# A change to a kernel

A Trainium2 kernel in Tile for eight cores. Each change is traced through the code before it is run; then its result is given, and at the end why.

## The inputs

From the reference program:

~~~python
D_MODEL = 2048
BATCH = 1
SEQ = 512
DEPTH = 1
CHUNK = 64
Q_BLOCK = 128
SB_HEADS = 8
SB_HEAD_DIM = 128
SB_WIDTH = SB_HEADS * SB_HEAD_DIM
SGU_GROUPS = 8
SGU_GROUP_DIM = 128
SGU_WIDTH = SGU_GROUPS * SGU_GROUP_DIM
SGU_LEN = 128
D_FF = 4 * D_MODEL
IN_COLS = 3 * SB_WIDTH + 2 * SGU_WIDTH + 2 * D_MODEL
EPS = 1e-6
kernel_name = "hybrid_stickbreak_sgu_block"
_drawn_inputs = setup_float32
def setup_float32(seed: int = 0) -> dict:
    key = jax.random.key(0)
    ks = jax.random.split(key, 16)
    f32 = jnp.float32
    nrm = lambda k, shape, s: jax.random.normal(k, shape, f32) * s
    return {
        "x": nrm(ks[0], (BATCH, SEQ, D_MODEL), 1.0),
        "g_mix": 1.0 + nrm(ks[1], (DEPTH, D_MODEL), 0.05),
        "w_in": nrm(ks[2], (DEPTH, D_MODEL, IN_COLS), D_MODEL ** -0.5),
        "g_q": 1.0 + nrm(ks[3], (DEPTH, SB_HEADS, SB_HEAD_DIM), 0.05),
        "g_k": 1.0 + nrm(ks[4], (DEPTH, SB_HEADS, SB_HEAD_DIM), 0.05),
        "sgu_ln_g": 1.0 + nrm(ks[5], (DEPTH, SGU_WIDTH), 0.05),
        "sgu_ln_b": nrm(ks[6], (DEPTH, SGU_WIDTH), 0.02),
        "w_spatial": nrm(ks[7], (DEPTH, SGU_GROUPS, SGU_LEN, SGU_LEN), SGU_LEN ** -0.5),
        "b_spatial": 1.0 + nrm(ks[8], (DEPTH, SGU_GROUPS, SGU_LEN), 0.05),
        "w_oa": nrm(ks[9], (DEPTH, SB_WIDTH, D_MODEL), SB_WIDTH ** -0.5),
        "w_ob": nrm(ks[10], (DEPTH, SGU_WIDTH, D_MODEL), SGU_WIDTH ** -0.5),
        "w_out": nrm(ks[11], (DEPTH, D_MODEL, D_MODEL), D_MODEL ** -0.5),
        "g_ff": 1.0 + nrm(ks[12], (DEPTH, D_MODEL), 0.05),
        "w_ff1": nrm(ks[13], (DEPTH, D_MODEL, D_FF), D_MODEL ** -0.5),
        "w_ff2": nrm(ks[14], (DEPTH, D_FF, D_MODEL), D_FF ** -0.5),
    }
def setup_float32(seed=0):
    import zlib
    import numpy as np
    out = dict(_drawn_inputs(seed))
    spreads = {}
    factors = {'g_q': 7.947, 'g_k': 7.617, 'sgu_ln_g': 3.799, 'sgu_ln_b': 8.0, 'b_spatial': 3.626}
    for name, (base, spread) in spreads.items():
        noise = np.random.default_rng([zlib.crc32(name.encode()), seed]).standard_normal(out[name].shape)
        drawn = base * np.exp(spread * noise) if base else spread * noise
        out[name] = __import__('jax').numpy.asarray(drawn.astype(out[name].dtype))
    for name, factor in factors.items():
        out[name] = (out[name] * factor).astype(out[name].dtype)
    return out
def setup_inputs():
    return {k: jnp.asarray(v).astype(jnp.bfloat16) for k, v in setup_float32(0).items()}
~~~

## The kernel

This version passes the check below.

~~~python
import concourse.bass as bass
from concourse import mybir
BF = mybir.dt.bfloat16
F32 = mybir.dt.float32
ALU = mybir.AluOpType
ACT = mybir.ActivationFunctionType
CORES = ("core_a", "core_b", "hbm")
GROUPS = [list(range(8))]
EPS = 1e-6
NEG = -30000.0
def input_shard_spec():
    return {
        "x": (None, None, CORES),
        "g_mix": (None, CORES),
        "g_q": (None, CORES, None),
        "g_k": (None, CORES, None),
        "sgu_ln_g": (None, CORES),
        "sgu_ln_b": (None, CORES),
        "w_spatial": (None, CORES, None, None),
        "b_spatial": (None, CORES, None),
        "w_oa": (None, None, CORES),
        "w_ob": (None, None, CORES),
        "w_out": (None, None, CORES),
        "g_ff": (None, CORES),
        "w_ff1": (None, None, CORES),
        "w_ff2": (None, None, CORES),
    }
def kernel(tc, ins, outs):
    nc = tc.nc
    PE, V, S, G, SP = nc.tensor, nc.vector, nc.scalar, nc.gpsimd, nc.sync
    out = outs[0]
    x = ins["x"]
    ET = mybir.EngineType
    DEP = mybir.DependencyInfo(mybir.DependencyClass.Sync, mybir.DependencyReason.DATA)
    with (
        tc.sbuf_pool(name="const", bufs=1) as cp,
        tc.sbuf_pool(name="acts", bufs=1) as ap_,
        tc.sbuf_pool(name="tmp", bufs=4) as tp,
        tc.psum_pool(name="mm", bufs=4) as mmp,
        tc.psum_pool(name="zz", bufs=2) as zzp,
        tc.psum_pool(name="sm", bufs=2) as smp,
        tc.manual_schedule(engines={ET.PE, ET.Activation, ET.DVE, ET.SP}),
    ):
        last = {}
        T = {}
        waiting = []
        def defer(n, fn):
            waiting.append([n, fn])
        def MM(*a, **k):
            last["pe"] = PE.matmul(*a, **k)
            for w in waiting:
                w[0] -= 1
            while waiting and waiting[0][0] <= 0:
                waiting.pop(0)[1]()
        def TR(*a):
            last["pe"] = PE.transpose(*a)
        def mm(dt=F32, shape=None):
            return mmp.tile(shape or [128, 512], dt, name="mm", tag="mm")
        def sm(shape, dt=F32):
            return smp.tile(shape, dt, name="sm", tag="sm")
        def A(i, shape, name):
            return ap_.tile(shape, BF, name=name, tag=f"A{i}")
        xo = ap_.tile([128, 4, 256], BF, name="xo")
        xr = x[0].rearrange("(t p) c -> p t c", p=128)
        S.dma_start(out=xo[:, 0:1], in_=xr[:, 0:1])
        S.dma_start(out=xo[:, 1:4], in_=xr[:, 1:4])
        pid = SP.partition_id()
        w_in = ins["w_in"]
        sp_loads = []
        def load_win(tile, c0, col, n, halves=(0, 1)):
            for kh in halves:
                d = SP.dma_start(
                    out=tile[:, kh * 8:(kh + 1) * 8, c0:c0 + n],
                    in_=w_in[0, kh * 1024:(kh + 1) * 1024, bass.ds(pid * n + col, n)].rearrange("(k p) c -> p k c", p=128),
                )
                sp_loads.append(d)
        pc = cp.tile([128, 2], BF, name="pc")
        S.dma_start(out=pc[:], in_=ins["g_mix"][0, :].rearrange("(k p) -> p k", p=128))
        S.preload_act_table_set("gelu_and_others")
        cols = cp.tile([128, 6], BF, name="cols")
        zer = cp.tile([128, 512], BF, name="zer")
        onesf = cp.tile([128, 128], F32, name="onesf")
        V.memset(onesf[:], 1.0)
        V.memset(zer[:], 0.0)
        identf = cp.tile([128, 128], F32, name="identf")
        G.affine_select(out=identf[:], in_=onesf[:], compare_op=ALU.is_equal, fill=0.0, base=0, pattern=[[-1, 128]], channel_multiplier=1)
        ident = cp.tile([128, 128], BF, name="ident")
        id_op = V.tensor_copy(ident[:], identf[:])
        mhalf = cp.tile([128, 4], F32, name="mhalf")
        V.memset(mhalf[:], -0.5)
        w_ga = A(4, [128, 16, 256], "w_ga")
        w_vv = A(5, [128, 16, 256], "w_vv")
        w_qk = A(6, [128, 16, 256], "w_qk")
        w_gb = A(7, [128, 16, 256], "w_gb")
        w_u = ap_.tile([128, 16, 128], BF, name="w_u", tag="G0")
        def load_ga(k0, k1):
            return SP.dma_start(
                out=w_ga[:, k0:k1, :],
                in_=w_in[0, k0 * 128:k1 * 128, bass.ds(pid * 256 + 5120, 256)].rearrange("(k p) c -> p k c", p=128),
            )
        load_ga(0, 8)
        load_ga(8, 14)
        def load_rest():
            first = len(sp_loads)
            load_win(w_qk, 0, 0, 128)
            load_win(w_qk, 128, 1024, 128)
            for kh in range(2):
                load_win(w_vv, 0, 2048, 128, (kh,))
                load_win(w_vv, 128, 4096, 128, (kh,))
            load_win(w_u, 0, 3072, 128)
            load_win(w_gb, 0, 7168, 256)
            tc.add_manual_dep(sp_loads[first].ins, last["pe"].ins.name, DEP, reason="the x exchange goes first")
        wsp = cp.tile([128, 128], BF, name="wsp")
        rows = cp.tile([128, 128], BF, name="rows")
        def load_small(after, pairs):
            for d_, s_ in pairs:
                d = S.dma_start(out=d_, in_=s_)
                tc.add_manual_dep(d.ins, after.ins.name, DEP, reason="the x exchange goes first")
        spatial_loads = (
            (wsp[:], ins["w_spatial"][0, 0, :, :]),
            (rows[:], ins["b_spatial"][0, 0, :].partition_broadcast(128)),
        )
        col_loads = (
            (cols[:, 0:1], ins["g_q"][0, :, :].rearrange("o p -> p o")),
            (cols[:, 1:2], ins["g_k"][0, :, :].rearrange("o p -> p o")),
            (cols[:, 2:3], ins["sgu_ln_g"][:, :].rearrange("o p -> p o")),
            (cols[:, 3:5], ins["g_ff"][0, :].rearrange("(k p) -> p k", p=128)),
            (cols[:, 5:6], ins["sgu_ln_b"][:, :].rearrange("o p -> p o")),
        )
        w_ab = ap_.tile([128, 2, 8, 256], BF, name="w_ab", tag="w_ab")
        w_ob, w_oa = w_ab[:, 0], w_ab[:, 1]
        w1 = [ap_.tile([128, 16, 256], BF, name=f"w1_{i}") for i in range(4)]
        w2 = [ap_.tile([128, 8, 2, 256], BF, name="w2_0")]
        queue = []
        def later(dst, src):
            queue.append((dst, src))
        def halves(tile, src, n):
            r = src.rearrange("(k p) c -> p k c", p=128)
            for kh in range(2):
                later(tile[:, kh * n:(kh + 1) * n, :], r[:, kh * n:(kh + 1) * n, :])
        halves(w_ob, ins["w_ob"][0], 4)
        halves(w_oa, ins["w_oa"][0], 4)
        def later_wo():
            T["w_o"] = ap_.tile([128, 16, 256], BF, name="w_o", tag="w_o")
            r_ = ins["w_out"][0].rearrange("(k p) c -> p k c", p=128)
            for kh in (1, 0):
                queue.insert(4, (T["w_o"][:, kh * 8:(kh + 1) * 8, :], r_[:, kh * 8:(kh + 1) * 8, :]))
        for i in range(4):
            halves(w1[i], ins["w_ff1"][0, :, i * 256:(i + 1) * 256], 8)
        def later_w2(i):
            for j in range(2):
                later(w2[i][:, :, j, :], ins["w_ff2"][0].rearrange("(r f j p) c -> p f j r c", r=8, f=4, j=2, p=128)[:, i, j])
        def pace(n=1):
            for _ in range(n):
                if queue:
                    dst, src = queue.pop(0)
                    d = SP.dma_start(out=dst, in_=src)
                    tc.add_manual_dep(d.ins, last["pe"].ins.name, DEP, reason="pace the weight loads")
        pc2 = cp.tile([128, 8], F32, name="pc2")
        gq = cp.tile([128, 1], F32, name="gq")
        trif = cp.tile([128, 128], F32, name="trif")
        tri = cp.tile([128, 128], BF, name="tri")
        mask = cp.tile([128, 384], BF, name="mask")
        nones = cp.tile([128, 128], BF, name="nones")
        epsc = cp.tile([128, 1], F32, name="epsc")
        nident = cp.tile([128, 128], BF, name="nident")
        onesm = cp.tile([128, 128], BF, name="onesm")
        gk, lng, gff, nlnb = pc2[:, 1:2], pc2[:, 2:3], pc2[:, 3:5], pc2[:, 6:7]
        G.affine_select(out=trif[:], in_=onesf[:], compare_op=ALU.is_ge, fill=0.0, base=0, pattern=[[-1, 128]], channel_multiplier=1)
        def warmup(warm, n):
            for _ in range(n):
                PE.matmul(warm[:], zer[:, 0:128], zer[:], start=True, stop=True)
        def more_consts():
            V.tensor_scalar(tri[:], trif[:], -1.0, None, ALU.mult)
            V.memset(mask[:, 128:256], 1.0)
            for c0 in (0, 256):
                V.tensor_scalar(mask[:, c0:c0 + 128], trif[:], -1.0, 1.0, ALU.mult, ALU.add)
            V.memset(epsc[:], EPS)
            V.memset(onesm[:], 1.0 / 128.0)
        cur = {}
        def open_group(outs_, n):
            cur["cm"] = tc.collective(replica_groups=GROUPS, shared_outs=outs_, sems=n)
            cur["cc"] = cur["cm"].__enter__()
            cur["i"] = 0
        def close_group():
            cur["cm"].__exit__(None, None, None)
        def allgather(dst, src, how="R p f -> S p R f"):
            cc, i = cur["cc"], cur["i"]
            cur["i"] += 1
            cc.remote_dma_broadcast_einops(dst, src, remote_sem=cc.sems[i], repeat=how)
            cc.wait_inc(cc.sems[i], 16, acquire=[dst])
        xT = [A(2, [128, 2, 8, 256], "xT0"), A(3, [128, 2, 8, 264], "xT1")]
        x_snd = ap_.tile([128, 1032], BF, name="x_snd", tag="xsnd")
        ssq = cp.tile([128, 4], F32, name="ssq")
        ssq_all = xT[1][:, 1, :, 256:264]
        r = cp.tile([128, 4], F32, name="r")
        rT = cp.tile([128, 512], F32, name="rT")
        def xk(h, k):
            return xT[h][:, :, k // 2, (k % 2) * 128:(k % 2) * 128 + 128]
        def xkt(tb, k):
            return xT[tb // 2][:, tb % 2, k // 2, (k % 2) * 128:(k % 2) * 128 + 128]
        def prep(tb):
            pt = mm(BF, [128, 2, 128])
            for m in range(2):
                TR(pt[:, m, :], xo[:, tb, m * 128:(m + 1) * 128], ident[:])
            d = V.tensor_tensor(x_snd[:, tb * 256:tb * 256 + 256].rearrange("p (m t) -> p m t", m=2), pt[:], pc[:].unsqueeze(2).to_broadcast([128, 2, 128]), ALU.mult)
            jk = tp.tile([128, 256], BF, name="jk0", tag="jk", bufs=2)
            S.activation(jk[:], xo[:, tb, :], ACT.Square, accum_out=ssq[:, tb:tb + 1])
            n = 256
            if tb == 3:
                n = 264
                V.tensor_copy(x_snd[:, 1024:1028], ssq[:])
                V.tensor_tensor(x_snd[:, 1028:1032], ssq[:], x_snd[:, 1024:1028], ALU.subtract)
            if tb < 2:
                for e in range(2):
                    allgather(xT[0][:, tb].rearrange("p r (m t) -> p r m t", m=2)[:, :, :, e * 64:e * 64 + 64],
                              x_snd[:, tb * 256:tb * 256 + 256].rearrange("p (m t) -> p m t", m=2)[:, :, e * 64:e * 64 + 64], "R p m t -> S p R m t")
            else:
                allgather(xT[1][:, tb - 2, :, 0:n], x_snd[:, tb * 256:tb * 256 + n])
            return d
        def stat():
            V.tensor_reduce(r[:], ssq_all.rearrange("p r (e t) -> p t r e", e=2), mybir.AxisListType.XY, ALU.add)
            V.tensor_scalar(r[:], r[:], 1.0 / 2048.0, EPS, ALU.mult, ALU.add)
            G.tensor_tensor(r[:], r[:], mhalf[:], ALU.pow)
        rd = [cp.tile([128, 2, 128], BF, name=f"rd{h}") for h in range(2)]
        def rdiag(h):
            for b in range(2):
                rc = r[:, 2 * h + b:2 * h + b + 1]
                V.tensor_scalar(rd[h][:, b], nident[:], rc, None, ALU.mult)
        def rbc(h):
            ps = sm([128, 256])
            MM(ps[:], nones[:], rd[h][:].rearrange("p a b -> p (a b)"), start=True, stop=True)
            V.tensor_copy(rT[:, hs(h)], ps[:])
        def hs(h):
            return slice(h * 256, h * 256 + 256)
        def rTb(h):
            return rT[:, hs(h)].unsqueeze(1).to_broadcast([128, 2, 256])
        def proj(ps, w, h, m):
            for k in range(16):
                MM(ps, w[:, k, m * 128:(m + 1) * 128], xk(h, k), start=(k == 0), stop=(k == 15))
        tga = ap_.tile([128, 2, 2, 256], F32, name="tga")
        tgb = ap_.tile([128, 2, 2, 256], F32, name="tgb")
        def gate_evac(ps, tg, h):
            V.tensor_tensor(tg[:, h], ps[:], rTb(h), ALU.mult)
        def gate_tanh(tg, h):
            S.activation(tg[:, h], tg[:, h], ACT.Tanh, scale=0.5)
        v_sb = ap_.tile([128, 4, 128], BF, name="v_sb")
        vg = ap_.tile([128, 4, 128], F32, name="vg")
        st = cp.tile([128, 4, 2], F32, name="st")
        def vv(tb):
            ps = mm(F32, [128, 256])
            for k in range(16):
                MM(ps[:], xkt(tb, k), w_vv[:, k, :], start=(k == 0), stop=(k == 15))
            S.mul(vg[:, tb, :], ps[:, 128:256], r[:, tb:tb + 1])
            V.tensor_scalar(v_sb[:, tb, :], ps[:, 0:128], r[:, tb:tb + 1], None, ALU.mult)
        def vgelu():
            for tb in range(4):
                S.activation(vg[:, tb, :], vg[:, tb, :], ACT.Gelu, accum_out=st[:, tb, 0:1])
                jk = tp.tile([128, 128], F32, name="jk", tag="jk", bufs=2)
                V.scalar_tensor_tensor(jk[:], vg[:, tb, :], 1.0, vg[:, tb, :], ALU.mult, ALU.mult, accum_out=st[:, tb, 1:2])
        st_all = cp.tile([128, 8, 8], F32, name="st_all")
        tot = cp.tile([128, 8], F32, name="tot")
        mom = cp.tile([128, 4], F32, name="mom")
        rstd = cp.tile([128, 4], F32, name="rstd")
        vn = ap_.tile([128, 4, 128], BF, name="vn")
        def ln_exchange():
            allgather(st_all[:], st[:].rearrange("p a b -> p (a b)"))
        def ln_stats():
            V.tensor_reduce(tot[:], st_all[:].rearrange("p r a -> p a r"), mybir.AxisListType.X, ALU.add)
            V.scalar_tensor_tensor(rstd[:], tot[:, 0:8:2], 1.0 / 1048576.0, tot[:, 0:8:2], ALU.mult, ALU.mult)
            V.scalar_tensor_tensor(rstd[:], tot[:, 1:8:2], 1.0 / 1024.0, rstd[:], ALU.mult, ALU.subtract)
            V.tensor_scalar(rstd[:], rstd[:], 0.0, EPS, ALU.max, ALU.add)
            G.tensor_tensor(rstd[:], rstd[:], mhalf[:], ALU.pow)
            V.tensor_scalar(mom[:], tot[:, 0:8:2], 1.0 / 1024.0, None, ALU.mult)
        def ln_apply():
            for tb in range(4):
                V.tensor_scalar(vn[:, tb, :], vg[:, tb, :], mom[:, tb:tb + 1], rstd[:, tb:tb + 1], ALU.subtract, ALU.mult)
        wT = cp.tile([128, 128], BF, name="wT")
        bias2 = cp.tile([128, 128], F32, name="bias2")
        def spatial_consts():
            V.tensor_copy(pc2[:, 0:6], cols[:])
            V.tensor_scalar(gq[:], pc2[:, 0:1], 128.0 ** -0.5, None, ALU.mult)
            V.tensor_scalar(nlnb, pc2[:, 5:6], -1.0, None, ALU.mult)
        def spatial_consts1():
            ps = sm([128, 128], BF)
            TR(ps[:], wsp[:], ident[:])
            V.tensor_copy(wT[:], ps[:])
            V.memset(wT[64:128, 0:64], 0.0)
        def spatial_consts2():
            ps = sm([128, 128])
            MM(ps[:], nones[:], wT[:], start=True, stop=True)
            V.scalar_tensor_tensor(bias2[:], ps[:], nlnb, rows[:], ALU.mult, ALU.add)
        qn = ap_.tile([128, 512], BF, name="qn")
        kn = ap_.tile([128, 512], BF, name="kn")
        qs = [None, None]
        sq = [None, None]
        facs = [None, None]
        def qk_evac(h, ps):
            qs[h] = tp.tile([128, 2, 256], F32, name="qs", tag="f2")
            V.tensor_tensor(qs[h][:], ps[:], rTb(h), ALU.mult)
            sq[h] = tp.tile([128, 512], BF, name="sq", tag="b1", bufs=6)
            S.activation(sq[h][:], qs[h][:].rearrange("p a b -> p (a b)"), ACT.Square)
        def qk_norm(h):
            ms = sm([128, 512])
            MM(ms[:], onesm[:], sq[h][:], start=True, stop=True)
            fac = facs[h] = tp.tile([128, 2, 256], F32, name="fac", tag="f2")
            facf = fac[:].rearrange("p a b -> p (a b)")
            S.activation(facf, ms[:], ACT.Ln, bias=epsc[:, 0:1])
            S.activation(facf, facf, ACT.Exp, scale=-0.5)
        def qk_scale(h):
            fac = facs[h]
            V.scalar_tensor_tensor(qn[:, hs(h)], qs[h][:, 0, :], gq[:, 0:1], fac[:, 0, :], ALU.mult, ALU.mult)
            V.scalar_tensor_tensor(kn[:, hs(h)], qs[h][:, 1, :], gk, fac[:, 1, :], ALU.mult, ALU.mult)
        ug = ap_.tile([128, 512], F32, name="ug")
        def uproj(h):
            ps = mm(F32, [128, 256])
            proj(ps[:], w_u, h, 0)
            V.tensor_tensor(ug[:, hs(h)], ps[:], rT[:, hs(h)], ALU.mult)
        def ugelu():
            S.activation(ug[:], ug[:], ACT.Gelu)
        o_snd = ap_.tile([128, 2, 256], BF, name="o_snd")
        s_snd = ap_.tile([128, 512], BF, name="s_snd")
        def sgu(b):
            h, e = b // 2, b % 2
            if e == 0:
                T["sg"] = sm([128, 2, 128])
            ps = T["sg"]
            MM(ps[:, e, :], vn[:, b, :], wT[:], start=True, stop=True)
            if e == 1:
                t1 = tp.tile([128, 2, 128], F32, name="t1", tag="f1", bufs=2)
                V.scalar_tensor_tensor(t1[:], ps[:], lng, bias2[:].unsqueeze(1).to_broadcast([128, 2, 128]), ALU.mult, ALU.add)
                V.tensor_tensor(s_snd[:, hs(h)], t1[:].rearrange("p a b -> p (a b)"), ug[:, hs(h)], ALU.mult)
                allgather(T["s_all"][:, h], s_snd[:, hs(h)])
        class Att:
            def __init__(self, h):
                self.h, self.nb = h, 2 * h + 2
                self.width = [512] * h + [384]
                self.hi, self.at, self.z, self.m, self.sp = [], [], [], [], []
                self.cols = []
                for sb in range(self.nb):
                    t0 = 128 if sb == self.nb - 1 else 0
                    self.cols.append((sb // 2, (sb % 2) * 256, 256 - t0, t0))
            def scores(self, p):
                h = self.h
                if h == 0:
                    zt = mm()
                else:
                    zt = zzp.tile([128, 512], F32, name="zz", tag="zz")
                self.z.append(zt)
                for sb in (2 * p, 2 * p + 1):
                    _, c0, n, t0 = self.cols[sb]
                    first = sb % 2 == 0
                    MM(zt[:, c0:c0 + n], kn[:, sb * 128:(sb + 1) * 128], qn[:, h * 256 + t0:h * 256 + 256], start=first, stop=True, skip_group_check=True)
            def soft_a(self, p):
                w, z = self.width[p], self.z[p]
                m = tp.tile([128, 512], F32, name="att_m", tag="f2")
                V.tensor_scalar(m[:, 0:w], z[:, 0:w], 30.0, None, ALU.min)
                S.activation(m[:, 0:w], m[:, 0:w], ACT.Exp)
                S.activation(m[:, 0:w], m[:, 0:w], ACT.Ln, bias=1.0)
                self.m.append(m)
            def soft_b(self, p):
                w, z, m = self.width[p], self.z[p], self.m[p]
                sp = tp.tile([128, 512], F32, name="att_sp", tag="f2")
                V.tensor_tensor(sp[:, 0:w], m[:, 0:w], z[:, 0:w], ALU.max)
                a = tp.tile([128, 512], BF, name="att_hi", tag="b1", bufs=6)
                if p == self.h:
                    V.tensor_tensor(a[:, 0:w], sp[:, 0:w], mask[:], ALU.mult)
                else:
                    V.tensor_copy(a[:, 0:w], sp[:, 0:w])
                self.hi.append(a)
                self.sp.append(sp)
            def soft_c(self, p):
                w = self.width[p]
                G.tensor_tensor(self.m[p][:, 0:w], self.sp[p][:, 0:w], self.hi[p][:, 0:w], ALU.subtract)
                if p == self.h:
                    d = self.m[p][:].rearrange("p (b c) -> p b c", b=2)[:, :, 0:128]
                    G.affine_select(out=d, in_=d, compare_op=ALU.is_ge, fill=-NEG, base=-1, pattern=[[0, 2], [1, 128]], channel_multiplier=-1)
            def sums(self):
                a = self.sm = tp.tile([128, 512], BF, name="att_sm", tag="b1", bufs=6)
                lo, hi = self.hi
                V.tensor_copy(a[:, 0:128], hi[:, 0:128])
                V.tensor_tensor(a[:, 128:256], hi[:, 128:256], hi[:, 256:384], ALU.add)
                V.tensor_tensor(a[:, 256:512], a[:, 0:256], lo[:, 256:512], ALU.add)
            def tails(self):
                nb, cols = self.nb, self.cols
                for sb in range(nb - 1, -1, -1):
                    p, c0, n, t0 = cols[sb]
                    zt = self.z[p]
                    MM(zt[:, c0:c0 + n], tri[:], self.hi[p][:, c0:c0 + n], start=False, stop=sb == nb - 1, skip_group_check=True)
                    if sb < nb - 2:
                        o_ = 256 * (nb - 3 - sb)
                        MM(zt[:, c0:c0 + n], nones[:], self.sm[:, o_:o_ + 256], start=False, stop=True, skip_group_check=True)
                    for s2 in range(sb + 1, nb) if sb >= nb - 2 else ():
                        p2, c2, n2, t2 = cols[s2]
                        d = t2 - t0
                        MM(zt[:, c0 + d:c0 + d + n2], nones[:], self.hi[p2][:, c2:c2 + n2], start=False, stop=s2 == nb - 1, skip_group_check=True)
                    if sb % 2 == 0:
                        w = self.width[p]
                        a = tp.tile([128, 512], BF, name="att_a", tag="at", bufs=2)
                        m = self.m[p]
                        V.tensor_tensor(m[:, 0:w], zt[:, 0:w], m[:, 0:w], ALU.subtract)
                        S.activation(a[:, 0:w], m[:, 0:w], ACT.Exp)
                        self.at.insert(0, a)
            def values(self):
                h = self.h
                po = sm([128, 256])
                for sb, (p, c0, n, t0) in enumerate(self.cols):
                    MM(po[:, t0:256], v_sb[:, sb, :], self.at[p][:, c0:c0 + n], start=(sb == 0), stop=(sb == self.nb - 1))
                V.tensor_copy(o_snd[:, h, :], po[:])
                allgather(T["o_all"][:, h], o_snd[:, h, :])
        m_snd = ap_.tile([128, 2, 2, 256], BF, name="m_snd")
        m_all = [None, None]
        def merge_a(h):
            pa = mm(F32, [128, 2, 256])
            for m in range(2):
                for k in range(8):
                    MM(pa[:, m, :], w_oa[:, k, m * 128:(m + 1) * 128], T["o_all"][:, h, k, :], start=(k == 0), stop=(k == 7))
            V.scalar_tensor_tensor(tga[:, h], tga[:, h], 1.0, pa[:], ALU.add, ALU.mult)
        def merge_b(h):
            for m in range(2):
                pb = mm(F32, [128, 256])
                for k in range(8):
                    MM(pb[:], w_ob[:, k, m * 128:(m + 1) * 128], T["s_all"][:, h, k, :], start=(k == 0), stop=(k == 7))
                tb_ = tp.tile([128, 256], F32, name="mb", tag="f1", bufs=2)
                V.scalar_tensor_tensor(tb_[:], tgb[:, h, m, :], 1.0, pb[:], ALU.add, ALU.mult)
                V.tensor_tensor(m_snd[:, h, m, :], tb_[:], tga[:, h, m, :], ALU.add)
                allgather(m_all[h][:, m], m_snd[:, h, m, :])
        xn = ap_.tile([128, 4, 256], BF, name="xn")
        g_all = [None, None]
        sx = cp.tile([128, 4], F32, name="sx")
        sx_all = cp.tile([128, 8, 4], F32, name="sx_all")
        rr2 = cp.tile([128, 4], F32, name="rr2")
        def wout(h):
            def send(b):
                tb = 2 * h + b
                pt = sm([128, 2, 128], BF)
                for m in range(2):
                    TR(pt[:, m, :], xn[:, tb, m * 128:(m + 1) * 128], ident[:])
                V.tensor_tensor(T["g_snd"][:, tb], pt[:], gff.unsqueeze(2).to_broadcast([128, 2, 128]), ALU.mult)
                allgather(g_all[h][:, b], T["g_snd"][:, tb].rearrange("p a b -> p (a b)"))
                if tb == 3:
                    allgather(sx_all[:], sx[:])
                    close_group()
            for b in range(2):
                tb = 2 * h + b
                ps = mm(F32, [128, 256])
                n = 0
                for m in range(2):
                    for rk in range(8):
                        MM(ps[:], m_all[h][:, m, rk, b * 128:(b + 1) * 128], T["w_o"][:, rk * 2 + m, :], start=(n == 0), stop=(n == 15))
                        n += 1
                V.scalar_tensor_tensor(xn[:, tb, :], ps[:], 0.5, xo[:, tb, :], ALU.mult, ALU.add)
                jk = tp.tile([128, 256], BF, name="jk2", tag="jk", bufs=2)
                S.activation(jk[:], xn[:, tb, :], ACT.Square, accum_out=sx[:, tb:tb + 1])
                defer(8, lambda b=b: send(b))
        def ff_scale():
            V.tensor_reduce(rr2[:], sx_all[:].rearrange("p r t -> p t r"), mybir.AxisListType.X, ALU.add)
            V.tensor_scalar(rr2[:], rr2[:], 1.0 / 2048.0, EPS, ALU.mult, ALU.add)
            V.reciprocal(rr2[:], rr2[:])
        act_tag = [[2, 3, 4, 5], [6, 7, 0, 1]]
        act_all = [None, None]
        def ff1(h):
            for fp in range(4):
                ps = mm(F32, [128, 2, 2, 128])
                for j in range(2):
                    for k in range(16):
                        MM(ps[:, j], w1[fp][:, k, j * 128:(j + 1) * 128],
                           g_all[h][:, :, k // 2, (k % 2) * 128:(k % 2) * 128 + 128], start=(k == 0), stop=(k == 15))
                if h == 0 and fp == 0:
                    for hh in range(2):
                        act_all[hh] = [A(act_tag[hh][f], [128, 8, 512], f"act{hh}{f}") for f in range(4)]
                    open_group([a[:] for hh in range(2) for a in act_all[hh]], 8)
                a = tp.tile([128, 512], BF, name="ft", tag="ft", bufs=3)
                pf = ps[:].rearrange("p a b c -> p (a b c)")
                rl = tp.tile([128, 512], F32, name="rl", tag="f2")
                S.activation(rl[:], pf, ACT.Relu)
                V.tensor_tensor(a[:], rl[:], pf, ALU.mult)
                allgather(act_all[h][fp][:], a[:])
                yield fp
        y_snd = ap_.tile([128, 4, 256], BF, name="y_snd")
        def ff2(tb):
            h, b = tb // 2, tb % 2
            if tb == 0:
                for hh in range(2):
                    full[hh] = ap_.tile([128, 2, 2048], BF, name=f"full{hh}", tag=("G0", "o_all")[hh])
                open_group([f[:] for f in full], 7)
            f = full[h][:, b, :].rearrange("p (r c) -> p r c", r=8)
            o = out[0, tb * 128:(tb + 1) * 128, :].rearrange("p (r c) -> p r c", r=8)
            for c0, c1 in (((0, 256),) if tb < 3 else ((0, 64), (64, 128), (128, 208), (208, 256))):
                ps = mm(F32, [128, c1 - c0])
                n = 0
                for fp in range(4):
                    for rk in range(8):
                        for j in range(2):
                            MM(ps[:], act_all[h][fp][:, rk, j * 256 + b * 128:j * 256 + b * 128 + 128], w2[fp][:, rk, j, c0:c1], start=(n == 0), stop=(n == 63))
                            n += 1
                V.scalar_tensor_tensor(y_snd[:, tb, c0:c1], ps[:], rr2[:, tb:tb + 1], xn[:, tb, c0:c1], ALU.mult, ALU.add)
                allgather(f[:, :, c0:c1], y_snd[:, tb, c0:c1])
                for r0, r1 in ((0, 8),) if c1 < 256 or 0 < tb < 3 else ((0, 4), (4, 8)):
                    SP.dma_start(out=o[:, r0:r1, c0:c1], in_=f[:, r0:r1, c0:c1])
        full = [None, None]
        T["o_all"] = ap_.tile([128, 2, 8, 256], BF, name="o_all", tag="o_all")
        T["s_all"] = ap_.tile([128, 2, 8, 256], BF, name="s_all", tag="s_all")
        open_group([xT[0][:], xT[1][:]], 6)
        warm = zzp.tile([128, 512], F32, name="warm", tag="zz")
        warmup(warm, 4)
        evs = [prep(tb) for tb in range(4)]
        close_group()
        d = load_ga(14, 16)
        tc.add_manual_dep(d.ins, evs[0].ins.name, DEP, reason="the first x exchange goes first")
        warmup(warm, 8)
        V.memset(nones[:], -1.0)
        V.tensor_scalar(nident[:], identf[:], -1.0, None, ALU.mult)
        more_consts()
        stat()
        rdiag(0)
        rdiag(1)
        pg = [mm(F32, [128, 2, 256]) for _ in range(2)]
        steps = [(tb, e * 64, 64, 0, 14) for tb in range(2) for e in range(2)]
        steps += [(0, 0, 128, 14, 16), (1, 0, 128, 14, 16), (2, 0, 128, 0, 16), (3, 0, 128, 0, 16)]
        for i, (tb, t0, n, k0, k1) in enumerate(steps):
            for m in range(2):
                for k in range(k0, k1):
                    c0 = (tb % 2) * 128 + t0
                    MM(pg[m][:, tb // 2, c0:c0 + n], w_ga[:, k, m * 128:(m + 1) * 128], xkt(tb, k)[:, t0:t0 + n],
                       start=(i == 0 and k == 0), stop=(k == 15), skip_group_check=True)
                    if i == 0 and m == 0 and k == 0:
                        load_small(last["pe"], spatial_loads + col_loads)
                        load_rest()
        def evac():
            rbc(0)
            rbc(1)
            for m in range(2):
                V.tensor_tensor(tga[:, :, m, :], pg[m][:], rT[:].rearrange("p (h t) -> p h t", h=2), ALU.mult)
                S.activation(tga[:, :, m, :], tga[:, :, m, :], ACT.Tanh, scale=0.5)
        ps = mm(F32, [128, 2, 256])
        ps2 = mm(F32, [128, 2, 256])
        defer(4, evac)
        proj(ps[:, 0, :], w_qk, 0, 0)
        proj(ps2[:, 0, :], w_qk, 1, 0)
        S.preload_act_table_set("natural_log_exp_and_others")
        for h in range(2):
            m_all[h] = A(h, [128, 2, 8, 256], f"m_all{h}")
        open_group([T["o_all"][:], T["s_all"][:], st_all[:], m_all[0][:], m_all[1][:]], 9)
        defer(10, spatial_consts1)
        proj(ps[:, 1, :], w_qk, 0, 1)
        qk_evac(0, ps)
        defer(13, lambda: qk_norm(0))
        spatial_consts()
        spatial_consts2()
        later_wo()
        proj(ps2[:, 1, :], w_qk, 1, 1)
        pace(4)
        qk_evac(1, ps2)
        qk_scale(0)
        att = [Att(0), Att(1)]
        defer(12, lambda: qk_norm(1))
        vv(0)
        pace(2)
        qk_scale(1)
        att[0].scores(0)
        att[0].soft_a(0)
        att[0].soft_b(0)
        vv(1)
        pace(2)
        att[1].scores(0)
        att[1].soft_a(0)
        att[0].soft_c(0)
        att[1].scores(1)
        att[1].soft_a(1)
        att[1].soft_b(0)
        def mid():
            att[0].tails()
            att[1].soft_b(1)
            att[1].sums()
            att[1].soft_c(1)
            att[1].soft_c(0)
        defer(22, mid)
        vv(2)
        pace(1)
        defer(43, att[0].values)
        vv(3)
        defer(31, att[1].tails)
        S.preload_act_table_set("gelu_and_others")
        vgelu()
        ln_exchange()
        S.preload_act_table_set("natural_log_exp_and_others")
        uproj(0)
        uproj(1)
        S.preload_act_table_set("gelu_and_others")
        ugelu()
        ln_stats()
        defer(25, att[1].values)
        ps = mm(F32, [128, 2, 256])
        pace(1)
        proj(ps[:, 0, :], w_gb, 0, 0)
        pace(1)
        ln_apply()
        proj(ps[:, 1, :], w_gb, 0, 1)
        gate_evac(ps, tgb, 0)
        gate_tanh(tgb, 0)
        ps = mm(F32, [128, 2, 256])
        for b in range(4):
            defer(8 + 2 * b, lambda b=b: sgu(b))
        proj(ps[:, 0, :], w_gb, 1, 0)
        proj(ps[:, 1, :], w_gb, 1, 1)
        gate_evac(ps, tgb, 1)
        gate_tanh(tgb, 1)
        pace(1)
        merge_a(0)
        merge_b(0)
        merge_a(1)
        pace(1)
        for h in range(2):
            g_all[h] = ap_.tile([128, 2, 8, 256], BF, name=f"g_all{h}", tag=("G0", "o_all")[h])
        merge_b(1)
        close_group()
        open_group([g_all[0][:], g_all[1][:], sx_all[:]], 5)
        T["g_snd"] = ap_.tile([128, 4, 2, 128], BF, name="g_snd", tag="xsnd")
        wout(0)
        wout(1)
        w2.append(ap_.tile([128, 8, 2, 256], BF, name="w2_1", tag="w_ab"))
        w2.append(ap_.tile([128, 8, 2, 256], BF, name="w2_2", tag="s_all"))
        w2.append(ap_.tile([128, 8, 2, 256], BF, name="w2_3", tag="w_o"))
        for i in range(4):
            later_w2(i)
        for h in range(2):
            for fp in ff1(h):
                if h == 0:
                    pace(3 if fp == 0 else 2)
        close_group()
        assert not queue, len(queue)
        ff_scale()
        for tb in range(4):
            ff2(tb)
        close_group()
~~~

## The check

Each version is built for the chip and then run in the instruction-level simulator with its race detector on. The run must end, and the outputs must be finite and agree with the reference within bounds. A version can fail by a data race, a semaphore race, a deadlock, NaN or inf, wrong values, a read of memory that it has not written, or a refusal by the build. The simulator fills memory that was never written with NaN and refuses most reads of bytes that still belong to an earlier tile. Tile gives a tile its slot at its first write; tiles of one tag take their slots in the order in which the code first writes them, while other ready work may be reordered; a deadlock over slots is found when the kernel is built.

## Change 1, to the kernel above

~~~diff
--- before.py
+++ after.py
@@ -104,18 +104,20 @@
             first = len(sp_loads)
             load_win(w_qk, 0, 0, 128)
             load_win(w_qk, 128, 1024, 128)
-            for kh in range(2):
-                load_win(w_vv, 0, 2048, 128, (kh,))
-                load_win(w_vv, 128, 4096, 128, (kh,))
+            load_win(w_vv, 0, 2048, 128, (0,))
+            load_win(w_vv, 128, 4096, 128, (0,))
+            load_win(w_vv, 0, 2048, 128, (1,))
+            small_loads(col_loads[:2])
+            load_win(w_vv, 128, 4096, 128, (1,))
             load_win(w_u, 0, 3072, 128)
+            small_loads(spatial_loads + col_loads[2:])
             load_win(w_gb, 0, 7168, 256)
             tc.add_manual_dep(sp_loads[first].ins, last["pe"].ins.name, DEP, reason="the x exchange goes first")
         wsp = cp.tile([128, 128], BF, name="wsp")
         rows = cp.tile([128, 128], BF, name="rows")
-        def load_small(after, pairs):
+        def small_loads(pairs):
             for d_, s_ in pairs:
-                d = S.dma_start(out=d_, in_=s_)
-                tc.add_manual_dep(d.ins, after.ins.name, DEP, reason="the x exchange goes first")
+                SP.dma_start(out=d_, in_=s_)
         spatial_loads = (
             (wsp[:], ins["w_spatial"][0, 0, :, :]),
             (rows[:], ins["b_spatial"][0, 0, :].partition_broadcast(128)),
@@ -278,8 +280,7 @@
         wT = cp.tile([128, 128], BF, name="wT")
         bias2 = cp.tile([128, 128], F32, name="bias2")
         def spatial_consts():
-            V.tensor_copy(pc2[:, 0:6], cols[:])
-            V.tensor_scalar(gq[:], pc2[:, 0:1], 128.0 ** -0.5, None, ALU.mult)
+            V.tensor_copy(pc2[:, 2:6], cols[:, 2:6])
             V.tensor_scalar(nlnb, pc2[:, 5:6], -1.0, None, ALU.mult)
         def spatial_consts1():
             ps = sm([128, 128], BF)
@@ -525,7 +526,6 @@
                     MM(pg[m][:, tb // 2, c0:c0 + n], w_ga[:, k, m * 128:(m + 1) * 128], xkt(tb, k)[:, t0:t0 + n],
                        start=(i == 0 and k == 0), stop=(k == 15), skip_group_check=True)
                     if i == 0 and m == 0 and k == 0:
-                        load_small(last["pe"], spatial_loads + col_loads)
                         load_rest()
         def evac():
             rbc(0)
@@ -542,16 +542,15 @@
         for h in range(2):
             m_all[h] = A(h, [128, 2, 8, 256], f"m_all{h}")
         open_group([T["o_all"][:], T["s_all"][:], st_all[:], m_all[0][:], m_all[1][:]], 9)
-        defer(10, spatial_consts1)
         proj(ps[:, 1, :], w_qk, 0, 1)
         qk_evac(0, ps)
         defer(13, lambda: qk_norm(0))
-        spatial_consts()
-        spatial_consts2()
         later_wo()
         proj(ps2[:, 1, :], w_qk, 1, 1)
         pace(4)
         qk_evac(1, ps2)
+        V.tensor_copy(pc2[:, 0:2], cols[:, 0:2])
+        V.tensor_scalar(gq[:], pc2[:, 0:1], 128.0 ** -0.5, None, ALU.mult)
         qk_scale(0)
         att = [Att(0), Att(1)]
         defer(12, lambda: qk_norm(1))
@@ -585,7 +584,10 @@
         vgelu()
         ln_exchange()
         S.preload_act_table_set("natural_log_exp_and_others")
+        spatial_consts()
+        defer(2, spatial_consts1)
         uproj(0)
+        spatial_consts2()
         uproj(1)
         S.preload_act_table_set("gelu_and_others")
         ugelu()
~~~

### Trace

1. Hunks in order.
- `load_rest`: the `w_vv` loop is unrolled with the same four slices. Calls to `small_loads` are inserted after the third slice (`col_loads[:2]`, into `cols[:, 0:2]`) and after `w_u` (`wsp`, `rows`, `cols[:, 2:6]`).
- `load_small` becomes `small_loads`: the queue moves from `S` to `SP` and the per-load manual dependency goes.
- `spatial_consts`: copies only `cols[:, 2:6]`, and the `gq` line leaves it.
- The step loop loses its `load_small` call.
- `defer(10, spatial_consts1)`, `spatial_consts()` and `spatial_consts2()` leave the qk region. The copy of `pc2[:, 0:2]` and the `gq` line enter before `qk_scale(0)`.
- After `ln_exchange()`: `spatial_consts()`, `defer(2, spatial_consts1)`, `uproj(0)`, `spatial_consts2()`, `uproj(1)`. This touches `wT`, `bias2`, `pc2` and tag `sm` (2 slots).

2. Names. `small_loads`, `col_loads` and `spatial_loads` are defined below `load_rest`, but `load_rest()` is first called in the step loop, far later, so the closures are bound. `spatial_loads + col_loads[2:]` joins two tuples. No caller of `load_small` remains. Closed.

3. Do the lost manual dependencies matter? `sp_loads[first]` is still the first `w_qk` load, because `small_loads` appends nothing to `sp_loads`. It carries the dependency on the first matmul. SP is listed in `manual_schedule`, so the small loads are issued behind it. They read only inputs and write fresh const tiles, so the removed dependency was pacing. Data order to the readers comes from Tile's tracked dependencies. HWDGE issue from SP is allowed for plain same-dtype loads. Closed.

4. `w_vv` slices. The old loop gave (0,2048,kh0), (128,4096,kh0), (0,2048,kh1), (128,4096,kh1). The new lines give the same four. All 16 k rows and all 256 columns are written. Closed.

5. `gq` and `gk`. `V.tensor_copy(pc2[:, 0:2], cols[:, 0:2])` and the `gq` line stand before `qk_scale(0)`, the first reader of both. `cols[:, 0:1]` and `cols[:, 1:2]` are loaded by `col_loads[:2]`. The operands are SBUF on Vector, and fp32 `pc2` is written from bf16. `lng` (column 2), `gff` (3:5) and column 5 for `nlnb` come from the later copy of 2:6. Their readers are `spatial_consts2`, `sgu` and `wout`, all after the new `spatial_consts()` call. Closed.

6. Removing one MM from the qk region shifts `qk_norm(0)`. It is deferred 13. Formerly `spatial_consts2` supplied one count and the next `proj` 12; now `proj(ps2[:, 1, :], w_qk, 1, 1)` has 16 MMs and fires it at the 13th. `qk_scale(0)` comes later in the code, so `facs[0]` exists. Closed.

7. Does `defer(2, spatial_consts1)` run during `uproj(0)`? The queue is FIFO: `while waiting and waiting[0][0] <= 0: waiting.pop(0)[1]()`. Only the head is tested, so whatever already waits has to be counted.
- Before `vv(2)`: `defer(22, mid)`. `vv(2)` has 16 MMs, leaving mid at 6.
- `defer(43, att[0].values)`: the queue is [mid 6, values 43].
- `vv(3)`: at its 6th MM mid reaches 0 and values is 37. mid runs `att[0].tails`, with nb = 2. For sb=1 there is one `tri` MM; for sb=0 there is one `tri` MM and one `nones` MM with s2=1. That is three MMs, so values is 34. The ten remaining MMs of `vv(3)` leave 24.
- `defer(31, att[1].tails)`: [values 24, tails 31].
- `vgelu` and `ln_exchange` issue no MM.
- `defer(2, spatial_consts1)`: [values 24, tails 31, consts1 2].

8. `uproj(0)` calls `proj` with 16 MMs. After the first: [23, 30, 1]. After the second: [22, 29, 0]; consts1 is due but the head is values at 22, so nothing pops. After the 16th: [8, 15, -14]. `spatial_consts1` has not run.

9. The next line is the direct call `spatial_consts2()`: `MM(ps[:], nones[:], wT[:], start=True, stop=True)`. Who has written `wT`? Its only writers are `V.tensor_copy(wT[:], ps[:])` and `V.memset(wT[64:128, 0:64], 0.0)`, both inside `spatial_consts1`. The other call to it, `defer(10, spatial_consts1)`, is removed by this diff. So at this point in program order `wT` has no writer at all. Dependency tracking follows program order, so the read gets no edge to the later write, and the tile has no slot yet, since a slot is given at the first write. This is a read of memory that was never written.

10. When does consts1 run? `spatial_consts2`'s own MM leaves [7, 14, -15]. In `uproj(1)` values pops at the 7th MM and issues two MMs, so tails goes to 5. Five MMs later tails pops, and its first inner MM finds consts1 at the head, overdue, and runs it. The transpose that feeds the write of `wT` therefore follows the read of `wT` in the PE code order, and PE is in `manual_schedule`, so no reordering puts the write ahead.

11. Effect on values, were the read allowed: unwritten SBUF is NaN, so `ps` and `bias2` become NaN and `sgu` carries that into `s_snd`. That would be met after the read itself.

12. Remaining places. Tag `sm` rotates two slots, and each of these users is evacuated by Vector right behind its write: `wT`'s copy, the `bias2` op, and `po`'s copy to `o_snd`; `ms` of the shifted `qk_norm(0)` is read by `S.activation` right behind its matmul. No second fault appears there. `wsp` and `rows` are loaded on SP long before use.

13. Weighing. The loads, `gq` and `pc2` moves hold. The FIFO deferral does not: `spatial_consts2` precedes `spatial_consts1` on every schedule, so `wT` is read before any write. The forecast is a failure by a read of never-written memory. Less likely, the build reports the unallocated tile under another name, or the NaN is reported first.

Verdict before the run: it reads memory that it has not written, or goes out of bounds (chance of passing: 3 in 100).

### Result

The version read memory that it had not written, or went out of bounds.

~~~text
concourse.bass_interp.WorkerFailure: Worker process crashed during simulation: 1 (exit code 1), 2 (exit code 1), 3 (exit code 1), 4 (exit code 1), 5 (exit code 1), 6 (exit code 1), 7 (exit code 1), 8 (exit code 1)
Worker 1 raised RuntimeError: Attempt to read data for sbuf tensor wT_176 (id: 54) accessed memory that's uninitialized
(The other workers' errors are in this exception's `raised`, and on stderr.)
~~~

## Trying a fix

Steps 8 and 9 found it: `wT_176` (id 54), named by Worker 1, is the `wT` that `spatial_consts2()` reads while `defer(2, spatial_consts1)` stands behind `values` and `tails`. The repair calls `spatial_consts1` directly, since appending to the FIFO cannot overtake those heads.

~~~diff
--- before.py
+++ after.py
@@ -586,5 +586,5 @@
         S.preload_act_table_set("natural_log_exp_and_others")
         spatial_consts()
-        defer(2, spatial_consts1)
+        spatial_consts1()
         uproj(0)
         spatial_consts2()
~~~

Both writers of `wT` now precede `uproj(0)` and the matmul that reads it. `TR` decrements no deferral, so `values` still pops at the 7th matmul of `uproj(1)` and `tails` at the 12th, ahead of `defer(25, att[1].values)`. The `sm` users stay evacuated in code order, and the SP loads wait on nothing later. A race or wrong value hidden behind the stopped run remains possible but unlikely. Chance of passing: 93 in 100.

The patched version passed the check.

The passing run confirms that the kernel with the early `wT` write meets the check; the patched version was not run on a chip. The patch cures the fault. It gives up the two-matmul delay inside `uproj(0)`; the moved loads and the late `gq` stay, though no run tested those hunks alone. By the code, moving `spatial_consts2()` below `uproj(1)` should also do (not run), since `spatial_consts1` fires within it.

## Why change 1 failed

The deciding rule, release of the head alone, comes from the `while` line in `MM`; the never-written read comes from the message. Before the change, `defer(10, spatial_consts1)` found an empty list and fired at the tenth matmul of `proj(ps[:, 1, :], w_qk, 0, 1)`, ahead of `spatial_consts2()`. A chip would be harmed too (not run): the matmul would sum leftover SBUF bytes into `bias2`, which `sgu` adds to the result.

The trace in hindsight. The forecast was right, and by the real cause. Step 7 decided it: it counted the entries already waiting and applied the head-only test, and steps 8 and 9 followed that to the unwritten `wT`. The counts in steps 7, 8 and 10 agree with the code when recounted. The message settles step 13's doubt about the form of the report: the build went through, and the simulator stopped at the read. The trace named no second fault, and the patched version's pass showed none.

To carry over. When a change moves a deferred writer in a kernel whose deferral list releases only its head, count the entries already waiting, and check that the writer fires before any call, direct or deferred, that reads its tile.
